# A change to a kernel

A Trainium2 kernel in raw Bass. Each change is traced through the code before it is run; then its result is given, and at the end why.

## The inputs

From the reference program:

~~~python
D_MODEL = 1024
BATCH = 1
SEQ = 4096
DEPTH = 1
D_MIX = D_MODEL
D_POOL = D_MIX // 2
D_MLSTM = D_MIX - D_POOL
POOL_WINDOWS = (2, 4, 8, 16)
N_POOL_GROUPS = len(POOL_WINDOWS)
POOL_GROUP_DIM = D_POOL // N_POOL_GROUPS
N_HEADS = 4
HEAD_DIM = D_MLSTM // N_HEADS
CONV_WIDTH = 4
CHUNK = 128
EPS = 1e-6
OFF_U = 0
OFF_ZP = OFF_U + D_POOL
OFF_Q = OFF_ZP + D_POOL
OFF_K = OFF_Q + D_MLSTM
OFF_V = OFF_K + D_MLSTM
OFF_O = OFF_V + D_MLSTM
OFF_ZM = OFF_O + D_MLSTM
OFF_G = OFF_ZM + D_MLSTM
D_IN_PROJ = OFF_G + 2 * N_HEADS
kernel_name = "hymba_pool_mlstm_adaln_block"
_drawn_inputs = setup_inputs
def setup_inputs(seed: int = 0) -> dict:
    key = jax.random.key(seed)
    ks = jax.random.split(key, 16)
    nrm = jax.random.normal
    f32 = jnp.float32
    x = nrm(ks[0], (BATCH, SEQ, D_MODEL), f32)
    c = nrm(ks[1], (BATCH, D_MODEL), f32)
    norm_g = 1.0 + 0.02 * nrm(ks[2], (DEPTH, D_MODEL), f32)
    w_ada = 0.5 * D_MODEL ** -0.5 * nrm(ks[3], (DEPTH, D_MODEL, 3 * D_MODEL), f32)
    b_ada = 0.01 * nrm(ks[4], (DEPTH, 3 * D_MODEL), f32)
    w_in = D_MODEL ** -0.5 * nrm(ks[5], (DEPTH, D_MODEL, D_IN_PROJ), f32)
    b_igate = 0.1 * nrm(ks[6], (DEPTH, N_HEADS), f32)
    b_fgate = jnp.linspace(3.0, 6.0, N_HEADS, dtype=f32)[None, :] + 0.1 * nrm(ks[7], (DEPTH, N_HEADS), f32)
    b_gates = jnp.concatenate([b_igate, b_fgate], axis=-1)
    conv_w = 0.5 * nrm(ks[8], (DEPTH, CONV_WIDTH, 2 * D_MLSTM), f32)
    conv_b = 0.02 * nrm(ks[9], (DEPTH, 2 * D_MLSTM), f32)
    w_pool = POOL_GROUP_DIM ** -0.5 * nrm(ks[10], (DEPTH, N_POOL_GROUPS, POOL_GROUP_DIM, POOL_GROUP_DIM), f32)
    ls_pool = 1.0 + 0.1 * nrm(ks[11], (DEPTH, D_POOL), f32)
    mh_norm_g = 1.0 + 0.02 * nrm(ks[12], (DEPTH, D_MLSTM), f32)
    w_out = D_MIX ** -0.5 * nrm(ks[13], (DEPTH, D_MIX, D_MODEL), f32)
    final_g = 1.0 + 0.02 * nrm(ks[14], (D_MODEL,), f32)
    return {"x": x, "c": c, "norm_g": norm_g, "w_ada": w_ada, "b_ada": b_ada,
            "w_in": w_in, "b_gates": b_gates, "conv_w": conv_w, "conv_b": conv_b,
            "w_pool": w_pool, "ls_pool": ls_pool, "mh_norm_g": mh_norm_g,
            "w_out": w_out, "final_g": final_g}
def setup_inputs(seed=0):
    import zlib
    import numpy as np
    out = dict(_drawn_inputs(seed))
    spreads = {}
    factors = {'norm_g': 8.0,
     'b_ada': 8.0,
     'conv_b': 64.0,
     'ls_pool': 3.945,
     'mh_norm_g': 64.0,
     'final_g': 8.827,
     'conv_w': 3.968}
    for name, (base, spread) in spreads.items():
        noise = np.random.default_rng([zlib.crc32(name.encode()), seed]).standard_normal(out[name].shape)
        drawn = base * np.exp(spread * noise) if base else spread * noise
        out[name] = __import__('jax').numpy.asarray(drawn.astype(out[name].dtype))
    for name, factor in factors.items():
        out[name] = (out[name] * factor).astype(out[name].dtype)
    return out
~~~

## The kernel

This version passes the check below. Parts that the changes do not touch are left out, as marked.

~~~python
from contextlib import ExitStack
import numpy as np
import concourse.bass as bass
from concourse import mybir
F32 = mybir.dt.float32
F32R = mybir.dt.float32r
BF16 = mybir.dt.bfloat16
ALU = mybir.AluOpType
ACT = mybir.ActivationFunctionType
AX = mybir.AxisListType
P = 128
D = 1024
KT = D // P
SEQ = 4096
BLK = 512
NB = SEQ // BLK
NC = BLK // P
NH = 4
# ... lines 19 to 21 left out
OFF_U, OFF_ZP, OFF_Q, OFF_K, OFF_V, OFF_O, OFF_ZM, OFF_G = (512 * i for i in range(8))
# ... lines 23 to 26 left out
V_UNITS = KT
V_HELD = 4
UNITS = V_UNITS + 2 * 24
# ... lines 30 to 35 left out
SLOT = 1152
# ... lines 37 to 55 left out
OFFSET = {"q": OFF_Q, "k": OFF_K, "z": OFF_ZM, "o": OFF_O, "u": OFF_U, "zp": OFF_ZP}
def unit0(name, i):
    return V_UNITS + 2 * TILES.index((name, i))
U_UNITS = [unit0("u", g) + half for g in range(4) for half in range(2)]
RAW_UNITS = [m for m in range(UNITS) if m not in U_UNITS]
RAW_NO = {m: n for n, m in enumerate(RAW_UNITS)}
# ... lines 62 to 64 left out
FOLD_TILE = 7
def build(nc, x, c, norm_g, w_ada, b_ada, w_in, b_gates, conv_w, conv_b, w_pool, ls_pool, mh_norm_g,
          w_out, final_g, consts, out):
    ring_at, _ = nc.bump_sbuf(RING * SLOT * 4)
    wo_at, _ = nc.bump_sbuf(KT * D * 4)
    with ExitStack() as ctx:
        def sb(name, shape, dt=F32):
            return ctx.enter_context(nc.sbuf_tensor("sb_" + name, shape, dt))
        def bank(name):
            return ctx.enter_context(nc.psum_tensor("ps_" + name, [P, 512], F32))
        def sem(name):
            return ctx.enter_context(nc.semaphore(name))
        hT_hi, hT_lo = sb("hT_hi", [P, KT, BLK], F32R), sb("hT_lo", [P, KT, BLK], F32R)
        wo_hi = sb("wo_hi", [P, KT, D], F32R)
        wo_raw = nc.alloc_sbuf_tensor_at("sb_wo_raw", [P, KT, D], F32, offset=wo_at)
        wo_lo = nc.alloc_sbuf_tensor_at("sb_wo_lo", [P, KT, D], F32R, offset=wo_at)
        w_raw = nc.alloc_sbuf_tensor_at("sb_w_raw", [P, RING, SLOT], F32, offset=ring_at)
        w_split = nc.alloc_sbuf_tensor_at("sb_w_split", [P, RING, SLOT], F32R, offset=ring_at)
        w_hi, w_lo = w_split[:, :, 0:512], w_split[:, :, 512:1024]
        wv_hi, wv_lo = w_split[:, :, 0:WV], w_split[:, :, V_LO:V_LO + WV]
        w_kept = nc.dram_tensor("w_kept", [UNITS, P, SLOT], F32, kind="Internal").ap()
        mixp_hi, mixp_lo = sb("mixp_hi", [P, NH, BLK], F32R), sb("mixp_lo", [P, NH, BLK], F32R)
        mixm_hi, mixm_lo = sb("mixm_hi", [P, 2, NH, P], F32R), sb("mixm_lo", [P, 2, NH, P], F32R)
        qT, kT, oz = sb("qT", [P, NH, BLK]), sb("kT", [P, NH, BLK]), sb("oz", [P, NH, BLK])
        v = sb("v", [P, NC, NH, P + 1])
        shifted = sb("shifted", [P, 2, HALO + BLK])
        acc_cv = sb("acc_cv", [P, HALO + BLK])
        tanh = sb("tanh", [P, BLK])
        halo_qk, halo_u = sb("halo_qk", [P, 8, CW - 1]), sb("halo_u", [P, NH, HALO])
        silu_zp = sb("silu_zp", [P, BLK])
        dmat = sb("dmat", [P, NH, P])
        q_in = sb("q_in", [P, NH, P])
        k_w = sb("k_w", [P, NH, P])
        hm = sb("hm", [P, NH, P])
        cmem = sb("cmem", [P, NH, P + 1])
# ... lines 100 to 105 stand in the diff
        cst = sb("cst", [P, K_END])
        warm = sb("warm", [P, NH, 15])
        par = sb("par", [P, C_END])
        gain, shift = sb("gain", [P, KT]), sb("shift", [P, KT])
        silu_c = sb("silu_c", [P, KT])
        mg4, ls2 = sb("mg4", [P, NH]), sb("ls2", [P, NH])
        bg = sb("bg", [P, 8])
        ones = sb("ones", [P, 1])
        g_pre = sb("g_pre", [P, NC, 8])
        g_abs, g_e, lf = sb("g_abs", [P, 16]), sb("g_e", [P, 16]), sb("lf", [P, 16])
        b_cum = sb("b_cum", [P, 32])
        a_pad = sb("a_pad", [P, P])
        inter_row = silu_zp[0:16, 0:P]
        aT, cmax, mp_diag = silu_zp[0:16, 0:P], silu_zp[0:16, P:2 * P], silu_zp[0:16, 2 * P:2 * P + 16]
        diag = sb("diag", [P, 16])
        m_prev, m_last = sb("m_prev", [P, 20]), sb("m_last", [P, 16])
        mp_col = sb("mp_col", [16, 1])
        m_row = sb("m_row", [P, P])
        m_wide, inter_wide = sb("m_wide", [P, NH, P], F32R), sb("inter_wide", [P, NH, P], F32R)
        chunk_sel = sb("chunk_sel", [P, NC], F32R)
        head_mask = sb("head_mask", [16, NH])
        expo = sb("expo", [P, 3, 16])
        row_sel = expo[:, 0, :]
        den, rden = sb("den", [P, NH]), sb("rden", [P, NH])
        h_sq, h_var, h_rs = sb("h_sq", [P, NH]), sb("h_var", [P, NH]), sb("h_rs", [P, NH])
        x_sq, x_var, x_rs = sb("x_sq", [P, 2]), sb("x_var", [P, 2]), sb("x_rs", [P, 2])
        o_sq, o_var, o_rs = sb("o_sq", [P, 2]), sb("o_var", [P, 2]), sb("o_rs", [P, 2])
# ... lines 133 to 140 left out
        fold_raw = [dmat[:, :, :].rearrange("p h t -> p (h t)"), x_in[:, 0, 0:512]]
# ... lines 142 to 149 left out
        wout_loaded = [sem(f"wout_loaded{k}") for k in range(KT)]
# ... lines 151 to 166 left out
        fold_loaded = [sem("fold_loaded0"), sem("fold_loaded1")]
        fold_T, fold_T_copied, fold_mm = sem("fold_T"), sem("fold_T_copied"), sem("fold_mm")
        fold_hi, fold_lo = sem("fold_hi"), sem("fold_lo")
        fold_kept = [sem("fold_kept0"), sem("fold_kept1")]
        y_ready = sem("y_ready")
        bro_full, bro_free = sem("bro_full"), sem("bro_free")
        sco_full, sco_free = sem("sco_full"), sem("sco_free")
# ... lines 174 to 181 left out
        y_hi, y_lo, m_hi, m_lo = sem("y_hi"), sem("y_lo"), sem("m_hi"), sem("m_lo")
        res_loaded = [sem("res_loaded0"), sem("res_loaded1")]
        stored = [sem("stored0"), sem("stored1")]
        o_sq_done, o_var_done, o_rs_done, o_ready = (
            sem("o_sq_done"), sem("o_var_done"), sem("o_rs_done"), sem("o_ready"))
# ... lines 187 to 189 left out
        w_in_v = w_in[0].rearrange("(k p) n -> p k n", p=P)
        w_ada_v = w_ada[0].rearrange("(k p) n -> p k n", p=P)
        ada_buf = [t[:, :, :].rearrange("p h (a n) -> p (h a) n", n=256) for t in (qT, kT, oz)]
        def reach(eng, sem, value):
            if not (isinstance(value, int) and value <= 0):
                eng.wait_ge(sem, value)
        def unit_used(eng, b, m):
            if m < V_UNITS - 1:
                eng.wait_ge(w_used, b * 31 + (m + 1))
            elif m == V_UNITS - 1:
                eng.wait_ge(v_done, b + 1)
            else:
                t, half = divmod(m - V_UNITS, 2)
                if half == 0:
# ... lines 204 to 220 left out
        def _(sp):
            def slot_free(b, m):
                before = range(UNITS) if m >= UNITS else range(m)
                same = [n for n in before if n % RING == m % UNITS % RING]
                if same:
                    unit_used(sp, b, same[-1])
            def kept_wait(m):
                sp.wait_ge(w_kept_done[m % RING], 16 * ([n for n in KEEP_ORDER if n % RING == m % RING].index(m) + 1))
            def load_raw(m, b=0):
                slot_free(b, m)
                if m - RING in (KEEP_FIRST if b == 0 else KEEP_SECOND):
                    kept_wait(m - RING)
                if m < V_UNITS:
                    src, dst = w_in_v[:, m, OFF_V:OFF_V + 512], w_raw[:, m % RING, V_LO:V_LO + 512]
                    sp.dma_start(w_raw[:, m % RING, V_LO + 512:V_LO + WV],
                                 w_in_v[:, m, OFF_G:OFF_G + 8]).then_inc(wg_loaded[m % RING], 16)
                else:
                    name, i = TILES[(m - V_UNITS) // 2]
                    half = (m - V_UNITS) % 2
                    off = OFFSET[name] + P * i
                    src = w_in_v[:, 4 * half:4 * half + 4, off:off + P]
                    dst = w_raw[:, m % RING, 512:1024].rearrange("p (k n) -> p k n", n=P)
                sp.dma_start(dst, src).then_inc(w_loaded[m % RING], 16)
            def keep_w(m, b=0):
                sp.wait_ge(w_lo_done, split_no(b, m) + 1)
                sp.dma_start(both(w_kept[m], m), both(w_split[:, m % RING, :], m).bitcast(F32)).then_inc(w_kept_done[m % RING], 16)
            def load_w(b, m):
                slot_free(b, m)
# ... lines 249 to 265 stand in the diff
                    sp.wait_ge(x_T, nb * PREPS + (2 * c - 2))
                elif c >= 2:
                    sp.wait_ge(par_ready, 1)
                    sp.wait_ge(x_sq_done, c - 1)
# ... lines 270 to 280 stand in the diff
            sp.wait_ge(rows_zeroed, 1)
            for at, src in ((C_NG, norm_g[0].rearrange("(t p) -> t p", p=P)), (C_C, c[0].rearrange("(t p) -> t p", p=P)),
                            (C_BA, b_ada[0].rearrange("(t p) -> t p", p=P)),
                            (C_CW, conv_w[0].rearrange("j (t p) -> (j t) p", p=P)),
                            (C_CB, conv_b[0].rearrange("(t p) -> t p", p=P)),
                            (C_LS, ls_pool[0].rearrange("(t p) -> t p", p=P)),
                            (C_MG, mh_norm_g[0].rearrange("(t p) -> t p", p=P))):
                sp.dma_start(rows[at:at + src.shape[0], :], src).then_inc(par_loaded, 16)
            def load_ada(g):
                if g == 11:
                    sp.wait_ge(gate_summed, 1)
                elif g >= 3:
                    sp.wait_ge(ada_used, g - 2)
                sp.dma_start(ada_buf[g % 3], w_ada_v[:, :, 256 * g:256 * g + 256]).then_inc(ada_loaded[g % 3], 16)
            def load_wout(k):
                sp.dma_start(wo_raw[:, k, :], w_out[0, P * k:P * k + P, :]).then_inc(wout_loaded[k], 16)
            for g in range(3):
                load_ada(g)
            load_x(0, 0, True)
            load_x(0, 1, True)
            for g in range(3, 8):
                load_ada(g)
                if g == 5:
                    load_x(0, 2, True)
                    load_x(0, 3, True)
            sp.dma_start(bg[:, :], b_gates[0].partition_broadcast(P)).then_inc(misc_loaded, 16)
            for m in range(4):
                load_raw(m)
            sp.dma_start(wpool[:, :, :], w_pool[0].rearrange("g c d -> c g d")).then_inc(misc_loaded, 16)
            for g in range(8, 11):
                load_ada(g)
            for m in range(4, RING):
                load_raw(m)
            load_ada(11)
            sp.dma_start(fg[:, :], final_g.partition_broadcast(P)).then_inc(fg_loaded, 16)
            def one_block(b, last, first=False, second=False):
                wout_units = {V_UNITS + 2 * k + 4: k for k in range(KT)} if first else {}
                if first:
                    keep_w(0)
                for m in range(RING, UNITS):
                    if first:
                        if m - RING + 1 in KEEP_FIRST:
                            keep_w(m - RING + 1)
                        if m in RAW_NO:
                            load_raw(m)
                        else:
                            f = U_UNITS.index(m)
                            if m - RING in KEEP_FIRST:
# ... lines 329 to 338 stand in the diff
                        if m in KEEP_SECOND:
                            load_raw(m, 1)
                        else:
                            if m - RING in KEEP_SECOND:
                                kept_wait(m - RING)
                            load_w(b, m)
                    else:
                        load_w(b, m)
                    if m in wout_units:
                        load_wout(wout_units[m])
                    if m == 46 and first:
                        sp.wait_ge(gate_bc, 1)
                        sp.wait_ge(fold_T, 2 * NH)
                    if m == (46 if first else 42) and not last:
                        load_x(b + 1, 0)
                        load_x(b + 1, 1)
                    if m == 50:
                        load_res(b, 0)
                        load_res(b, 1)
                if first:
                    for m in range(UNITS - RING + 1, UNITS):
                        if m in RAW_NO:
                            keep_w(m)
                    for m in range(UNITS - RING, UNITS):
                        if m in RAW_NO:
                            kept_wait(m)
                if not last:
# ... lines 366 to 381 left out
            for i in range(2):
                sp.wait_ge(stored[i], 16 * 2 * NB)
        @block.tensor
        def _(pe):
# ... lines 386 to 389 left out
            def prep(nb, p, src=x_in):
                c, half = p // 2, p % 2
                if half == 0:
# ... lines 393 to 395 left out
                for i in range(4):
                    k = 4 * half + i
# ... lines 398 to 401 left out
            pe.transpose(kv[0][:, 0:P], x_res[:, 0, 0:P], ident).then_inc(par_T, 1)
# ... lines 403 to 410 left out
            def gate_broadcast():
                pe.wait_ge(gate_summed, 4)
                pe.wait_ge(v_copied_act, 1)
                for n in range(KT):
                    dst = kv[n // 4][:, chunk(n % 4)]
                    pe.matmul(dst, col(par, C_BA + 2 * KT + n), ident, start=True, stop=False)
# ... lines 417 to 423 left out
            for p in range(2, PREPS):
                prep(0, p, x_in if p < 4 else x_res)
            pe.wait_ge(setup_done, 1)
            def one_block(b, last_block, first=False, second=False):
                def acc_wait(name, i):
                    t = TASK[name, i]
                    reach(pe, acc_free[t % 2], b * (TASKS // 2) + t // 2)
                    return acc[t % 2]
                def w_wait(m):
                    if (first and m in RAW_NO) or (second and m in KEEP_SECOND):
# ... lines 434 to 436 left out
                def tile(name, i):
                    dst = acc_wait(name, i)
                    for half in range(2):
                        m = unit0(name, i) + half
                        w_wait(m)
                        for k in range(4):
                            kk = 4 * half + k
                            last = split3(dst[:, :], w_hi[:, m % RING, chunk(k)], w_lo[:, m % RING, chunk(k)],
                                          hT_hi[:, kk, :], hT_lo[:, kk, :], kk == 0, kk == KT - 1)
                        if half == 0:
# ... lines 447 to 449 left out
                def bro_wait(u):
                    reach(pe, bro_free, b * B_USES + u)
                def v_part(k, chunks):
                    w_wait(k)
                    left, right = slice(0, 256), slice(256, WV)
                    for j in chunks:
                        st_hi, st_lo = hT_hi[:, k, chunk(j)], hT_lo[:, k, chunk(j)]
                        split3(v_left[j], st_hi, st_lo, wv_hi[:, k % RING, left], wv_lo[:, k % RING, left],
                               k == 0 and j % 2 == 0, k == KT - 1 and j % 2 == 1)
                        last = split3(v_right[j][:, 0:WV - 256], st_hi, st_lo, wv_hi[:, k % RING, right],
                                      wv_lo[:, k % RING, right], k == 0, k == KT - 1)
                    return last
                pe.wait_ge(h_lo, b * PREPS + PREPS // 2)
                reach(pe, c_done, b * NC)
                reach(pe, sco_free, b * S_USES)
# ... lines 465 to 468 left out
                for k in range(V_UNITS):
                    last = v_part(k, (2, 3) if k < V_HELD else range(NC))
                    last.then_inc(w_used if k < KT - 1 else v_done, 1)
                def fold_transposed(f):
# ... lines 473 to 476 left out
                    pe.wait_ge(fold_loaded[f % 2], 16 * (f // 2 + 1))
                    for i in range(4):
                        last = pe.transpose(num[0][:, chunk(i)], fold_raw[f % 2][:, chunk(i)], ident)
                    last.then_inc(fold_T, 1)
                def fold_product(f):
                    pe.wait_ge(fold_T_copied, f + 1)
                    if f:
                        pe.wait_ge(fold_lo, f)
# ... lines 485 to 487 left out
                for t, (name, i) in enumerate(TILES[:16]):
                    tile(name, i)
                    if t == 1 and first:
# ... lines 491 to 508 left out
                    if first and 0 <= t - FOLD_TILE - 1 < 2 * NH:
                        fold_product(t - FOLD_TILE - 1)
                    if first and 0 <= t - FOLD_TILE < 2 * NH:
                        fold_transposed(t - FOLD_TILE)
                def heads_to_scores(j):
# ... lines 514 to 518 left out
                    reach(pe, sco_free, b * S_USES + SCO["qk", j])
                    for h in range(NH):
                        last = pe.matmul(sco[:, chunk(h)], kT[:, h, chunk(j)], qT[:, h, chunk(j)], start=True, stop=True)
# ... lines 522 to 525 left out
                def keys_transposed(j):
                    if first and j == 0:
                        pe.wait_ge(wout_scaled, KT)
                    reach(pe, c_done, b * NC + j)
# ... lines 530 to 536 left out
                def numerator_and_update(j):
                    if first and j == 0:
                        pe.wait_ge(fold_lo, 2 * NH)
                    pe.wait_ge(sco_free, b * S_USES + (SCO["qk", j] + 1))
                    pe.wait_ge(bro_free, b * B_USES + (7 + 2 * j))
                    reach(pe, h_ready, b * NC + j)
# ... lines 543 to 562 left out
                    inter_rows(j)
                    tile("zp", j)
                    if j > 0:
                        hm_transposed(j - 1)
                    numerator_and_update(j)
                def out_m(i):
                    j, cols = i // 2, slice(512 * (i % 2), 512 * (i % 2) + 512)
                    dst = acc_wait("out", i)
                    if first and i == 0:
                        pe.wait_ge(wout_lo_done, KT)
                    if i % 2 == 0:
                        pe.wait_ge(m_lo, b * NC + (j + 1))
                    for h in range(NH):
                        split3(dst[:, :], mixm_hi[:, j % 2, h, :], mixm_lo[:, j % 2, h, :],
                               wo_hi[:, NH + h, cols], wo_lo[:, NH + h, cols], h == 0, False)
                def out_p(i):
                    j, cols = i // 2, slice(512 * (i % 2), 512 * (i % 2) + 512)
                    dst = acc[TASK["out", i] % 2]
                    if i == 0:
                        pe.wait_ge(y_lo, b * NH + NH)
                    for g in range(NH):
                        last = split3(dst[:, :], mixp_hi[:, g, chunk(j)], mixp_lo[:, g, chunk(j)],
                                      wo_hi[:, g, cols], wo_lo[:, g, cols], False, g == NH - 1)
                    last.then_inc(acc_full, 1)
                def prep_next(p):
                    if not last_block:
                        if p == 0:
# ... lines 590 to 598 stand in the diff
                    out_p(i)
                    if i == 1:
                        hm_transposed(3)
                    if i in (2, 4, 6):
                        prep_next(i)
                        prep_next(i + 1)
            one_block(0, False, True)
            for b in range(1, NB - 1):
                one_block(b, False, second=b == 1)
            one_block(NB - 1, True)
        @block.scalar
        def _(act):
            def split_w(m, b=0):
                if m not in (RAW_NO if b == 0 else KEEP_SECOND):
                    return
                act.wait_ge(w_loaded[m % RING], 16 * (b * SLOT_LOADS[m % RING] + m // RING + 1))
                if m < V_UNITS:
                    act.wait_ge(wg_loaded[m % RING], 16 * (m // RING + 1))
                hi, lo = halves(m)
                act.activation(w_split[:, m % RING, hi], w_raw[:, m % RING, lo], ACT.Copy).then_inc(w_hi_done, 1)
            def prep_sq(nb, c, src=x_in):
                act.wait_ge(x_loaded[c % 2], 16 * (nb * 2 + (c // 2 + 1)))
                act.activation(junk, src[:, c % 2, :], ACT.Square,
                               accum_out=x_sq[:, c % 2:c % 2 + 1]).then_inc(x_sq_done, 1)
            def prep_hi(nb, p):
                act.wait_ge(h_full, nb * PREPS + (p + 1))
                act.activation(hT_hi[:, 4 * (p % 2):4 * (p % 2) + 4, chunk(p // 2)], full[p % 2][:, :, :],
                               ACT.Copy).then_inc(h_hi, 1)
            act.wait_ge(par_ready, 1)
            act.activation(tanh[:, 0:KT], par[:, C_C:C_C + KT], ACT.Tanh, scale=0.5).then_inc(c_tanh, 1)
# ... lines 629 to 632 left out
            for c in range(2, NC):
                act.wait_ge(x_sq_done, c)
                act.wait_ge(x_var_done, c - 1)
                prep_sq(0, c, x_res)
# ... lines 637 to 643 left out
            def one_block(b, last_block, first=False, second=False):
# ... lines 645 to 648 left out
                def tanh_wait(n):
                    if n == 0:
                        act.wait_ge(x_sq_done, b * NC + NC)
                        reach(act, o_sq_done, b * NC)
# ... lines 653 to 655 left out
                        act.wait_ge(qk_ready, b * 8 + n)
                    else:
                        t = TASK[name, i]
                        act.wait_ge(acc_free[t % 2], b * (TASKS // 2) + (t // 2 + 1))
                def v_copy(n):
                    return act.activation(v[:, 2 * n:2 * n + 2, 0:2, 0:P],
                                          kv[n][:, :].rearrange("p (j h d) -> p j h d", h=2, d=P), ACT.Copy)
                if first:
                    for m in range(4, 12):
                        split_w(m)
                act.wait_ge(v_done, b + 1)
                v_copy(0)
                act.wait_ge(g_abs_done, b + 1)
                act.activation(g_e[:, :], g_abs[:, :], ACT.Exp, scale=-1.0).then_inc(g_exp_done, 1)
                act.wait_ge(g_exp_done, b + 1)
                act.activation(g_e[:, :], g_e[:, :], ACT.Ln, bias=1.0).then_inc(g_ln_done, 1)
                v_copy(1).then_inc(v_copied_act, 1)
                def inter_exponents():
                    act.wait_ge(m_ready, b + 1)
                    act.activation(inter_row, m_row[0:16, :], ACT.Exp, scale=-1.0,
                                   bias=mp_col[:, :]).then_inc(inter_row_ready, 1)
                def exponents():
                    act.wait_ge(expo_ready, b + 1)
                    act.activation(expo[:, :, :], expo[:, :, :], ACT.Exp, scale=-1.0).then_inc(expo_done, 1)
                def fold_turn(f):
                    act.wait_ge(fold_T, f + 1)
                    if f:
# ... lines 683 to 688 stand in the diff
                        act.wait_ge(fold_kept[f % 2], 32 * (f // 2))
                    act.activation(mixm_hi[:, f % 2, :, :], num[1][:, :].rearrange("p (k n) -> p k n", n=P),
# ... lines 691 to 696 stand in the diff
                    if name in "qk":
                        if t > 1:
                            act.wait_ge(shifted_free, b * 8 + (t - 1))
                        else:
                            reach(act, pooled_ready, b * NH)
                        act.activation(shifted[:, t % 2, HALO:], src[:, :], ACT.Copy).then_inc(free, 1)
                        if first or second:
                            split_w(m + 1, b)
                        act.wait_ge(conv_done, b * 8 + (t + 1))
                        tanh_wait(t)
                        act.activation(tanh[:, :], acc_cv[:, HALO:], ACT.Tanh, scale=0.5).then_inc(tanh_ready, 1)
                        if first and t > WOUT_TILE:
                            wout_high(t - WOUT_TILE - 1)
                    else:
                        tanh_wait(t)
                        if name == "z":
                            act.activation(tanh[:, :], src[:, :], ACT.Tanh, scale=0.5).then_inc(tanh_ready, 1)
                        else:
                            act.activation(tanh[:, :], src[:, :], ACT.Tanh, scale=0.5).then_inc(o_tanh, 1)
                            act.wait_ge(o_tanh, b * NH + (i + 1))
                            act.activation(tanh[:, :], tanh[:, :], ACT.Identity, scale=mg4[:, i:i + 1],
                                           bias=mg4[:, i:i + 1]).then_inc(tanh_ready, 1)
                        if first or second:
                            split_w(m + 1, b)
                        if first and t - WOUT_TILE - 1 < KT:
                            wout_high(t - WOUT_TILE - 1)
                    if t == 5:
                        inter_exponents()
                    if t == 8:
                        exponents()
                    if first and 0 <= t - FOLD_TILE - 1 < 2 * NH:
# ... lines 728 to 733 stand in the diff
                        last = act.activation(junk[:, chunk(h)], hm[:, h, :], ACT.Square, accum_out=h_sq[:, h:h + 1])
                    last.then_inc(h_sq_done, 1)
                def y_high(g):
                    act.wait_ge(y_ready, b * NH + (g + 1))
                    act.activation(mixp_hi[:, g, :], silu_zp[:, :], ACT.Copy).then_inc(y_hi, 1)
                def m_high(j):
                    act.wait_ge(sco_free, b * S_USES + (SCO["hm", j] + 1))
                    if j >= 2:
                        act.wait_ge(acc_full, b * TASKS + (TASK["out", 2 * j - 3] + 1))
                    act.activation(mixm_hi[:, j % 2, :, :], oz[:, :, chunk(j)], ACT.Copy).then_inc(m_hi, 1)
                for j in range(NC):
                    m = unit0("u", j) + 4
                    if j > 0:
                        squares(j - 1)
                    act.wait_ge(bro_free, b * B_USES + (6 + 2 * j))
                    act.activation(dmat[:, :, :], dmat[:, :, :], ACT.Exp, scale=-1.0).then_inc(d_exp, 1)
                    if first and m < UNITS:
                        split_w(m)
                    src, free = acc_wait("u", j)
                    if j > 0:
                        act.wait_ge(pooled_ready, b * NH + j)
                    else:
                        act.wait_ge(shifted_free, b * 8 + 8)
                    act.activation(shifted[:, 0, HALO:], src[:, :], ACT.Copy).then_inc(free, 1)
                    if first and m < UNITS:
                        split_w(m + 1)
                    if j > 0:
                        y_high(j - 1)
                    if j >= 2:
                        m_high(j - 2)
                    if first and m + 2 < UNITS:
                        split_w(m + 2)
                    reach(act, h_sq_done, b * NC + j)
                    if j >= 2 and not last_block:
                        prep_sq(b + 1, j - 2)
                        act.wait_ge(x_sq_done, (b + 1) * NC + (j - 1))
                    src, free = acc_wait("zp", j)
                    tanh_wait(16 + j)
                    act.activation(tanh[:, :], src[:, :], ACT.Tanh, scale=0.5).then_inc(tanh_ready, 1)
                    if first and m + 2 < UNITS:
                        split_w(m + 3)
                def out_sq(j):
# ... lines 776 to 779 left out
                    elif j < 3 and not last_block:
# ... lines 781 to 783 left out
                    act.activation(junk, x_res[:, j % 2, :], ACT.Square,
# ... lines 785 to 803 left out
        def _(pool):
# ... lines 805 to 830 left out
            def one_block(b, last_block, first=False, second=False):
                def h_rsqrt(j):
                    rsqrt(h_var_done, b * NC + (j + 1), h_rs[:, :], h_var[:, :], h_rs_done)
                if first:
# ... lines 835 to 839 left out
                for j in range(NC):
# ... lines 841 to 843 left out
                    for n in range(m, m + 4):
                        if first and n < UNITS:
# ... lines 846 to 849 left out
                for i in range(8):
# ... lines 851 to 855 left out
                    if i % 2:
                        j = i // 2
                        rsqrt(o_var_done, b * NC + (j + 1), o_rs[:, j % 2:j % 2 + 1], o_var[:, j % 2:j % 2 + 1], o_rs_done)
# ... lines 859 to 863 left out
        def _(dve):
# ... lines 865 to 874 left out
            def in_turn():
                reach(dve, *latest[0])
# ... lines 877 to 888 left out
            def prep_full(nb, p, first=False):
                in_turn()
                dve.wait_ge(x_T, nb * PREPS + (p + 1))
                if not first:
# ... lines 893 to 899 left out
            V.memset(x_res[:, 0, 0:P], 0.0).then_inc(rows_zeroed, 1)
# ... lines 901 to 921 left out
            step(V.scalar_tensor_tensor(silu_c[:, :], tanh[:, 0:KT], 1.0, par[:, C_C:C_C + KT], ALU.add, ALU.mult))
# ... lines 923 to 927 left out
            def weighted_sum(g, last_dst, mark):
# ... lines 929 to 932 left out
                for k in range(1, KT):
                    in_turn()
                    dst = buf[:, 0, :] if k < KT - 1 else last_dst
                    ins = V.scalar_tensor_tensor(dst, buf[:, k, :], silu_c[:, k:k + 1], buf[:, 0, :], ALU.mult, ALU.add)
                    if k < KT - 1:
# ... lines 938 to 947 left out
            for g in range(8):
# ... lines 949 to 951 left out
                if c_next is not None:
                    prep_var(0, c_next)
                    prep_scale(0, c_next, x_in if c_next < 2 else x_res)
            in_turn()
            dve.wait_ge(ada_used, 8)
            step(V.tensor_tensor(shift[:, :], kv[1][:, 0:KT], par[:, C_BA:C_BA + KT], ALU.add))
            step(V.tensor_tensor(gain[:, :], kv[1][:, KT:2 * KT], par[:, C_BA + KT:C_BA + 2 * KT], ALU.add))
            in_turn()
            step(V.scalar_tensor_tensor(gain[:, :], gain[:, :], 1.0, par[:, C_NG:C_NG + KT], ALU.add, ALU.mult))
# ... lines 961 to 986 left out
            def one_block(b, last_block, first=False):
# ... lines 988 to 995 left out
                if first:
                    for n in range(4):
                        sum_gate(n)
                else:
                    did(o_ready, b * NC)
# ... lines 1001 to 1071 left out
                                             head_mask[:, :].unsqueeze(2).broadcast_to([16, NH, P]), ALU.mult))
                    in_turn()
                    for src, wide in ((m_row[0:16, :], m_wide), (inter_row, inter_wide)):
                        for h in range(NH):
                            last = V.scalar_tensor_tensor(wide[LO_ROW:LO_ROW + 16, h, :], src, head_mask[:, h:h + 1],
                                                          wide[0:16, h, :].bitcast(F32), ALU.mult, ALU.subtract)
                    last.then_inc(rows_lo, 1)
                    did(rows_lo, b + 1)
                gates_read()
                for t, (name, i) in enumerate(TILES[:16]):
                    in_turn()
                    if name in "qk":
                        sh = shifted[:, t % 2, :]
                        tap = [par[:, C_CW + 8 * n + t:C_CW + 8 * n + t + 1] for n in range(CW)]
                        step(V.tensor_copy(sh[:, HALO - 3:HALO], halo_qk[:, t, :]))
                        dve.wait_ge(acc_free[t % 2], b * (TASKS // 2) + (t // 2 + 1))
                        step(V.tensor_scalar(acc_cv[:, HALO:], sh[:, HALO:], tap[3], par[:, C_CB + t:C_CB + t + 1],
                                             ALU.mult, ALU.add))
                        for n in (2, 1, 0):
                            in_turn()
                            ins = V.scalar_tensor_tensor(acc_cv[:, HALO:], sh[:, HALO - 3 + n:HALO - 3 + n + BLK], tap[n],
                                                         acc_cv[:, HALO:], ALU.mult, ALU.add)
                            if n:
                                step(ins)
                            else:
                                ins.then_inc(conv_done, 1)
                                did(conv_done, b * 8 + (t + 1))
# ... lines 1099 to 1104 stand in the diff
                    elif name == "z":
                        src, free = acc_wait(name, i)
                        dve.wait_ge(tanh_ready, b * TANHS + (t + 1))
                        V.scalar_tensor_tensor(oz[:, i, :], tanh[:, :], 1.0, src[:, :], ALU.add, ALU.mult).then_inc(free, 1)
                        did(free, b * (TASKS // 2) + (TASK[name, i] // 2 + 1))
                    else:
                        src, free = acc_wait(name, i)
                        dve.wait_ge(tanh_ready, b * TANHS + (t + 1))
                        V.tensor_tensor(oz[:, i, :], tanh[:, :], oz[:, i, :], ALU.mult).then_inc(free, 1)
                        did(free, b * (TASKS // 2) + (TASK[name, i] // 2 + 1))
                    if t == 0:
                        log_gates()
                    if t == 2:
                        running_max()
                    if t == 4:
                        maxima()
                    if t == 6:
                        exponents()
                    if t == 8:
                        wide_rows()
                    if first and t > WOUT_TILE and t - WOUT_TILE <= KT:
                        wout_low(t - WOUT_TILE - 1)
                    if first and 0 <= t - WOUT_TILE < KT:
                        wout_scale(t - WOUT_TILE)
                    if first and 0 <= t - FOLD_TILE - 1 < 2 * NH:
                        f = t - FOLD_TILE - 1
                        in_turn()
                        dve.wait_ge(fold_hi, f + 1)
                        V.tensor_tensor(mixm_lo[:, f % 2, :, :], num[1][:, :].rearrange("p (k n) -> p k n", n=P),
                                        mixm_hi[:, f % 2, :, :].bitcast(F32), ALU.subtract).then_inc(fold_lo, 1)
                        did(fold_lo, f + 1)
                if first:
# ... lines 1137 to 1195 left out
                def m_low(j):
                    in_turn()
                    dve.wait_ge(m_hi, b * NC + (j + 1))
                    V.tensor_tensor(mixm_lo[:, j % 2, :, :], oz[:, :, chunk(j)], mixm_hi[:, j % 2, :, :].bitcast(F32),
                                    ALU.subtract).then_inc(m_lo, 1)
                    did(m_lo, b * NC + (j + 1))
                def windows(g):
# ... lines 1203 to 1208 left out
                    for n in range(levels):
                        dst, lo, by = (shifted[:, 1, :], acc_cv[:, :])[n % 2], 2 ** (n + 1) - 1, 2 ** n
                        in_turn()
                        step(V.tensor_tensor(dst[:, lo:], src[:, lo:], src[:, lo - by:HALO + BLK - by], ALU.add))
# ... lines 1213 to 1215 left out
                    step(V.tensor_copy(halo_u[:, g, :], sh[:, BLK:]))
# ... lines 1217 to 1221 left out
                for j in range(NC):
# ... lines 1223 to 1244 left out
                    V.scalar_tensor_tensor(q_in[:, :, :], qT[:, :, chunk(j)], QK_SCALE,
# ... lines 1246 to 1256 left out
                        m_low(j - 2)
                    if j >= 2 and not last_block:
                        prep_var(b + 1, j - 2)
                    in_turn()
                    src, free = acc_wait("zp", j)
                    dve.wait_ge(tanh_ready, b * TANHS + (17 + j))
                    V.scalar_tensor_tensor(silu_zp[:, :], tanh[:, :], 1.0, src[:, :], ALU.add, ALU.mult).then_inc(free, 1)
                    did(free, b * (TASKS // 2) + (TASK["zp", j] // 2 + 1))
                    y_mixed(j)
                    if j > 0:
                        m_mixed(j - 1)
                    if j >= 2 and not last_block:
                        prep_scale(b + 1, j - 2)
                def add_residual(i):
                    j, s = i // 2, slice(512 * (i % 2), 512 * (i % 2) + 512)
                    in_turn()
                    src, free = acc_wait("out", i)
                    if i % 2 == 0:
                        dve.wait_ge(res_loaded[j % 2], 16 * (b * 2 + (j // 2 + 1)))
                    V.tensor_tensor(x_res[:, j % 2, s], src[:, :], x_res[:, j % 2, s], ALU.add).then_inc(free, 1)
                    did(free, b * (TASKS // 2) + (TASK["out", i] // 2 + 1))
                def out_var(j):
                    s = slice(j % 2, j % 2 + 1)
                    in_turn()
                    dve.wait_ge(o_sq_done, b * NC + (j + 1))
                    V.tensor_scalar(o_var[:, s], o_sq[:, s], 1.0 / D, EPS, ALU.mult, ALU.add).then_inc(o_var_done, 1)
                    did(o_var_done, b * NC + (j + 1))
# ... lines 1284 to 1290 stand in the diff
                step(V.memset(warm[:, :, :], 1.0))
                heads(3)
                update_c(3)
                head_var(3)
                y_low(3)
                head_norm(3)
                for i in range(8):
                    add_residual(i)
                    if i % 2 == 0 and not last_block:
                        prep_full(b + 1, i)
                        prep_full(b + 1, i + 1)
                    if i in (2, 4, 6):
                        out_norm(i // 2 - 1)
                    if i in (1, 3) and not last_block:
                        prep_var(b + 1, 2 + i // 2)
                    if i % 2:
                        out_var(i // 2)
                    if i == 1:
                        m_mixed(3)
                    if i in (1, 3):
                        m_low(2 + i // 2)
                    if i in (1, 3) and not last_block:
                        prep_scale(b + 1, 2 + i // 2)
                out_norm(3)
                assert count[0] == DVE_STEPS, count[0]
            one_block(0, False, True)
            for b in range(1, NB - 1):
# ... lines 1318 to 1337 left out
~~~

## The check

Each version is built for the chip and then run in the instruction-level simulator with its race detector on. The run must end, and the outputs must be finite and agree with the reference within bounds. A version can fail by a data race, a semaphore race, a deadlock, NaN or inf, wrong values, a read of memory that it has not written, or a refusal by the build. The simulator fills memory that was never written with NaN and refuses most reads of bytes that still belong to an earlier tile.

## Change 1, to the kernel above

~~~diff
--- before.py
+++ after.py
@@ -100,6 +100,7 @@
         x_in = sb("x_in", [P, 2, D])
         x_res = sb("x_res", [P, 2, D])
         full = [dmat, k_w]
+        normed = qT[:, :, :].rearrange("p (a h) n -> p a (h n)", a=2)
         junk = tanh[:, :].bitcast(BF16)
         fg = sb("fg", [P, D])
         wpool = q_in
@@ -249,17 +250,9 @@
                 n = m % UNITS
                 sp.dma_start(both(w_split[:, n % RING, :], m).bitcast(F32), both(w_kept[n], m)).then_inc(w_loaded[n % RING], 16)
             def load_fold(f):
-                if f >= 2:
-                    sp.wait_ge(fold_T, f - 1)
                 off = OFF_U + P * (f // 2)
                 sp.dma_start(fold_raw[f % 2].rearrange("p (k n) -> p k n", n=P),
                              w_in_v[:, 4 * (f % 2):4 * (f % 2) + 4, off:off + P]).then_inc(fold_loaded[f % 2], 16)
-            def keep_fold(f):
-                m = U_UNITS[f]
-                sp.wait_ge(fold_lo, f + 1)
-                for n, t in enumerate((mixm_hi, mixm_lo)):
-                    sp.dma_start(w_kept[m][:, 512 * n:512 * n + 512], t[:, f % 2, :, :].rearrange("p h t -> p (h t)").bitcast(F32)).then_inc(
-                        fold_kept[f % 2], 16)
             def load_x(nb, c, setup=False):
                 dst = x_in
                 if not setup:
@@ -270,11 +263,11 @@
                     dst = x_res
                 sp.dma_start(dst[:, c % 2, :], x[0, bass.ds(nb * BLK + c * P, P), :]).then_inc(x_loaded[c % 2], 16)
             def load_res(b, j):
-                reach(sp, stored[j % 2], 16 * (b * 2 + j // 2))
+                reach(sp, o_ready, b * NC + (j - 1))
                 sp.dma_start(x_res[:, j % 2, :], x[0, bass.ds(b * BLK + j * P, P), :]).then_inc(res_loaded[j % 2], 16)
             def store(b, j):
                 sp.wait_ge(o_ready, b * NC + (j + 1))
-                sp.dma_start(out[0, bass.ds(b * BLK + j * P, P), :], x_res[:, j % 2, :]).then_inc(stored[j % 2], 16)
+                sp.dma_start(out[0, bass.ds(b * BLK + j * P, P), :], normed[:, j % 2, :]).then_inc(stored[j % 2], 16)
             sp.dma_start(cst[:, :], consts[:, 0:K_END]).then_inc(cst_loaded, 16)
             sp.dma_start(warm[:, :, :].rearrange("p g n -> p (g n)"), consts[:, K_END:K_END + K_COR]).then_inc(misc_loaded, 16)
             rows = x_res[:, 0, 0:P]
@@ -329,10 +322,8 @@
                                 kept_wait(m - RING)
                             sp.wait_ge(fold_kept[f % 2], 32 * (f // 2 + 1))
                             load_w(b, m)
-                        if m - 26 in range(2 * KT) and m % 2 == 0:
-                            load_fold((m - 26) // 2)
-                        if m - 33 in range(2 * KT) and m % 2 == 1:
-                            keep_fold((m - 33) // 2)
+                        if m in (14, 16):
+                            load_fold((m - 14) // 2)
                     elif second:
                         if m - RING + 1 in KEEP_SECOND:
                             keep_w(m - RING + 1, 1)
@@ -590,9 +581,9 @@
                             pe.wait_ge(h_ready, b * NC + NC)
                         prep(b + 1, p)
                 out_m(0)
+                out_m(1)
                 prep_next(0)
                 prep_next(1)
-                out_m(1)
                 for i in range(8):
                     if i > 1:
                         out_m(i)
@@ -683,6 +674,16 @@
                         act.wait_ge(fold_mm, f)
                     act.activation(fold_turned[:, :, :], num[0][:, :].rearrange("p (k n) -> p k n", n=P),
                                    ACT.Copy).then_inc(fold_T_copied, 1)
+                def load_fold(f):
+                    off = OFF_U + P * (f // 2)
+                    act.dma_start(fold_raw[f % 2].rearrange("p (k n) -> p k n", n=P),
+                                  w_in_v[:, 4 * (f % 2):4 * (f % 2) + 4, off:off + P]).then_inc(fold_loaded[f % 2], 16)
+                def keep_fold(f):
+                    act.wait_ge(fold_lo, f + 1)
+                    for n, half in enumerate((mixm_hi, mixm_lo)):
+                        act.dma_start(w_kept[U_UNITS[f]][:, 512 * n:512 * n + 512],
+                                      half[:, f % 2, :, :].rearrange("p h t -> p (h t)").bitcast(F32)).then_inc(
+                            fold_kept[f % 2], 16)
                 def fold_high(f):
                     act.wait_ge(fold_mm, f + 1)
                     if f >= 2:
@@ -691,6 +692,8 @@
                                    ACT.Copy).then_inc(fold_hi, 1)
                 for t, (name, i) in enumerate(TILES[:16]):
                     m = V_UNITS + 2 * t + 4
+                    if first and 0 <= t - FOLD_TILE - 2 < 2 * NH:
+                        keep_fold(t - FOLD_TILE - 2)
                     if first or second:
                         split_w(m, b)
                     src, free = acc_wait(name, i)
@@ -728,6 +731,10 @@
                         fold_high(t - FOLD_TILE - 1)
                     if first and 0 <= t - FOLD_TILE < 2 * NH:
                         fold_turn(t - FOLD_TILE)
+                        if t - FOLD_TILE + 2 < 2 * NH:
+                            load_fold(t - FOLD_TILE + 2)
+                if first:
+                    keep_fold(2 * NH - 1)
                 def squares(j):
                     act.wait_ge(h_ready, b * NC + (j + 1))
                     for h in range(NH):
@@ -1099,6 +1106,9 @@
                         V.tensor_copy(halo_qk[:, t, :], sh[:, HALO + BLK - 3:HALO + BLK]).then_inc(shifted_free, 1)
                         dve.wait_ge(tanh_ready, b * TANHS + (t + 1))
                         dve.wait_ge(conv_done, b * 8 + (t + 1))
+                        if t == 0:
+                            for i2 in range(2):
+                                reach(dve, stored[i2], 16 * 2 * b)
                         V.scalar_tensor_tensor((qT if name == "q" else kT)[:, i, :], tanh[:, :], 1.0, acc_cv[:, HALO:],
                                                ALU.add, ALU.mult).then_inc(qk_ready, 1)
                         did(qk_ready, b * 8 + (t + 1))
@@ -1284,7 +1294,8 @@
                 def out_norm(j):
                     in_turn()
                     dve.wait_ge(o_rs_done, b * NC + (j + 1))
-                    V.scalar_tensor_tensor(x_res[:, j % 2, :], x_res[:, j % 2, :], o_rs[:, j % 2:j % 2 + 1], fg[:, :],
+                    reach(dve, stored[j % 2], 16 * (b * 2 + j // 2))
+                    V.scalar_tensor_tensor(normed[:, j % 2, :], x_res[:, j % 2, :], o_rs[:, j % 2:j % 2 + 1], fg[:, :],
                                            ALU.mult, ALU.mult).then_inc(o_ready, 1)
                     did(o_ready, b * NC + (j + 1))
                 in_turn()
~~~

### Trace

1. The hunks in order.
 - `normed` is a [P,2,1024] view of `qT`. No new allocation.
 - SP `load_fold` loses its `fold_T` wait, and SP `keep_fold` goes.
 - `load_res` waits on `o_ready` instead of `stored`; `store` reads `normed`.
 - In the SP loop, folds 0 and 1 load at m = 14 and 16. The later loads and all keeps leave.
 - PE: `out_m(1)` moves ahead of `prep_next(0)` and `prep_next(1)`.
 - ACT gains `load_fold` and `keep_fold` DMAs (semaphores `fold_loaded`, `fold_kept`), a keep at the top of tiles 9 to 15, a load after `fold_turn`, and a closing `keep_fold(7)`.
 - DVE: waits on `stored` at t == 0 and in `out_norm`, which now writes `normed`.

2. Shape and size. `qT` is [P,4,512]; grouping (a h) with a=2 gives 1024 contiguous floats per half. `normed[:, j % 2, :]` matches the `x_res` row and the DRAM row. DVE operands stay fp32 in SBUF. Closed.

3. May `out_norm(0)` write `qT` while it is still read? It runs at i == 2, after `heads(3)`. The DVE read into `q_in` for j=3 is earlier and `in_turn` precedes the write. The PE read in `pe.matmul(sco..., kT..., qT...)` for j=3 comes before the matmuls that `heads(3)` consumes. The waits inside `heads` are left out, but it takes PE results of chunk 3, and the Trainium skill states that matmuls complete in program order. No printed conflict.

4. Next block's writes to `qT`. At t == 0 DVE waits for both `stored[i2]` ≥ 32b. Each semaphore gets two stores of 16 per block, so b=1 needs 32, b=7 needs 224. That is every store of earlier blocks, and the wait precedes the first `qT` write whichever of q or k comes first. For b=0 `reach` skips it.

5. Reuse inside a block. `out_norm(2)` waits `stored[0]` ≥ 16(2b+1), which is store (b,0); `out_norm(3)` waits the same on `stored[1]` for (b,1). Can this hang? `add_residual(4)` already needed `load_res(b,2)`, which the old code held on store (b,0), so that store stands earlier on SP. The same holds for j=3. For step 4, stores (b,2) and (b,3) lie in lines left out, but the printed next `one_block` holds no `store`, so they come before its loop. None of the loads before them waits on tile 0 of b+1. No cycle in print.

6. `load_res`. j=2 waits `o_ready` ≥ 4b+1: `out_norm(0)` has finished reading `x_res` slot 0, and the ACT square came before it through `o_sq_done`, `o_var_done`, `o_rs_done`. j=3 waits 4b+2. j=0 waits 4b-1, i.e. `out_norm(2)` of the block before; j=1 waits 4b. At b=0 the values are -1 and 0, skipped as the old wait of 0 was. The increments of `res_loaded` and `stored` remain serialized: a later store follows an `out_norm` that waited for the earlier one.

7. ACT fold loads. After `fold_turn(f)`, which waits `fold_T` ≥ f+1, ACT loads f+2 into the same `fold_raw`. The transposes of f are done. f runs 0 to 5, so loads 2 to 7 are all issued, load 7 at t=12 for PE use at t=14. `fold_loaded[0]` gets 16 from SP, then 16 from ACT only after PE passed its wait. No semaphore race.

8. ACT keeps. `keep_fold(f)` at t=f+9 waits `fold_lo` ≥ f+1, made by DVE at t=f+8. That needs `fold_hi` f+1 and `tanh_ready`, both issued by ACT in tile f+8. No cycle. `keep_fold(7)` follows the loop. `fold_high(f)` at t=f+8 waits `fold_kept` for f-2, issued at t=f+7: f=2 at t=10 against keep 0 at t=9. Each keep adds 32, and the next of that parity is issued after the wait for the previous one.

9. SP against the keeps. m=40 needs keep 0 (ACT t=9), m=45 needs keep 3 (t=12), m=52 keep 6 (t=15), m=53 keep 7. ACT at t=15 splits units 42 and 43, loaded before m=44. `sp.wait_ge(fold_T, 2 * NH)` at m=46 needs PE t=14, units 36 and 37, and load 7 from ACT. Closes without a hang.

10. Does a keep DMA still read `mixm_hi` when `m_high(0)` overwrites it? Keep 6 reads slot 0, and `m_high(0)` runs at j=2. By then printed waits show unit u2 loaded, which covers folds 4 and 5 only. The waits after the DVE tile loop under `if first:` are left out, and `m_high` follows `sco_free` from DVE. A wait there could cover it. The old keep was also a DMA, but moving it to another queue changes which DMAs it shares a queue with. Not settled by print.

11. Early loads at m=14 and 16. Are `dmat` and `x_in[:, 0, 0:512]` free? `load_raw(14)` first waits for the slot's former unit. RING is left out; units with a `w_used` increment come after the chunk 2,3 products, which need all of `hT`, so the last `full[0]` = `dmat` reads are over and `x_in` slot 0 has been transposed. That closes the prep readers.

12. Another user of `x_in` exists: the wait on `gate_bc` before `load_x(1,0)` suggests the gate sums sit in `x_in` until `gate_broadcast`. At m=28 SP was well past tile 1 on PE; at m=16 it need not be. If the sums lay in slot 0, columns 0 to 511, fold load 1 would race with them. `sum_gate`'s destination is left out. Slot 1 holds all 1024 sums exactly, and `fold_raw` was put in slot 0, which fits disjoint places. Open, but leaning safe.

13. PE reorder. `out_m(1)` takes the other `acc` bank, freed by DVE after zp 3, before any out task. It shares `mixm` slot 0, already waited for through `m_lo`. `out_p(0)` and `out_p(1)` follow in loop order, each bank holding one open group. No dependence on `prep_next`.

14. Weighing. The aliasing of `qT` and the moved queues are matched by waits. The riskiest new access with a printed answer is the write of the next queries over `normed`, closed by `reach(dve, stored[i2], 16 * 2 * b)`. What remains is a possible race on `x_in` slot 0 at m=16, or on `mixm` after keep 6; both rest on unseen lines. The forecast is a pass, with a data race as the chief alternative.

Verdict before the run: it passes the check (chance of passing: 70 in 100).

### Result

The version failed with a data race.

~~~text
RaceCondition: Single-core race (core 0)
WRITE(sb_mixm_hi) without proper synchronization with prior op READ(sb_mixm_hi) that updates fold_kept0 to 112, but this WRITE only waited on fold_kept0 >= 96. The prior op is SDMA packets on HWDGE queue of Activation (qActDynamicHW) engines 0,1,2,3,4,5,6,7,8,9,10,11,12,13,14,15 (#18 on engine 0).
Prior Instruction I-11901 : ACT DMACopy wait:S[fold_lo]>=7 out=[dt.float32@w_kept_set+7667712:[[1152, 128], [1, 512]]] in=[dt.float32@sb_mixm_hi_set:[[1024, 128], [1, 512]]] queue=qActDynamicHW mode=Copy oob_is_err=True cce_op=AluOpType.bypass single_packet=False ant_dge_precooked=True  update:S[fold_kept0]+=16
Current Instruction I-11963 : ACT Activation wait:S[sco_free]>=4 out=[dt.float32r@sb_mixm_hi_set:[[1024, 128], [1, 512]]] in=[dt.float32@sb_oz_set:[[2048, 128], [512, 4], [1, 128]], 0, 1, 0] func=ActivationFunctionType.Copy  update:S[m_hi]++1
~~~

## Trying a fix

Step 10 left this open: the unfinished read is keep 6 on ACT's queue (`fold_lo` >= 7, `fold_kept0` to 112), the write `m_high(0)` (`sco_free` >= 4), ordered only after 96. The repair must make `m_high` wait for 128; slot 1 takes the same wait.

~~~diff
--- before.py
+++ after.py
@@ -745,4 +745,6 @@
                     act.activation(mixp_hi[:, g, :], silu_zp[:, :], ACT.Copy).then_inc(y_hi, 1)
                 def m_high(j):
+                    if first and j < 2:
+                        act.wait_ge(fold_kept[j], 32 * NH)
                     act.wait_ge(sco_free, b * S_USES + (SCO["hm", j] + 1))
                     if j >= 2:
~~~

Four keeps of 32 bring each `fold_kept` to 128, so the first write of either `mixm_hi` slot follows both of its reads. `m_low` waits `m_hi`, so `mixm_lo` is covered too. ACT issues keeps 6 and 7 before `m_high(0)`, and they need only `fold_lo`, so no hang arises. The open risk is a later fault hidden behind this one, in `normed` or `load_res`; their printed waits look sufficient. Chance of passing: 87 in 100.

The patched version passed the check.

The run confirms the wait for slot 0, and by the semaphore count this cures the fault, though the patched version was not run on a chip. No run tested the slot 1 wait alone, and by the trace's unit numbers (`TILES` is left out) it repeats an order that SP's wait at m = 53 and tile u3 already give. "both of its reads" is wrong: four keeps read each slot, and `fold_high` writes it earlier.

## Why change 1 failed

The Trainium skill gives the rule: within one queue of one SDMA engine, a later descriptor's completion shows that an earlier one has finished reading. A DMA on another queue shows nothing of the kind; the reading DMA's own full semaphore count does. Before the change SP issued keeps 6 and 7 at m = 45 and 47, ahead of the loads of units 48 and 49, which tile u2 awaits. This protected the reads if those loads use every SDMA engine that the keeps used; `TILES`, `both` and the end of `w_wait`, on which this rests, are left out. On ACT's queue the keeps no longer stand ahead of those loads. A chip is exposed too.

The trace in hindsight. Step 10 held the right pair and then let it go with "Not settled by print". The write needs only the read to be over, and `m - 33` puts the old keep ahead of a load that u2 needs, on the same queue. Comparing the old issue place with the new one would have shown a guard lost with the move. Step 14 then called the moved queues "matched by waits", against step 10.

The load into `x_in` at m = 16, which step 12 suspected, is unchanged in the patched version, and the check found no fault in it.

To carry over. When a DMA that reads a buffer moves to another engine's queue, find which later DMA on the old queue was awaited before the buffer's next write, and see that some order takes its place: a wait for the full count of the moved DMA and of any others that share its semaphore, a wait for a later DMA on the new queue over the same engines, or another chain of waits that already follows from such a count. The same holds for any DMA on SP's or ACT's queue that reads a buffer which a compute instruction is due to write again.
